# A change to a kernel

A Trainium2 kernel in Tile for eight cores. Each change is traced through the code before it is run; then its result is given, and at the end why.

## The inputs

From the reference program:

~~~python
D_MODEL = 1024
BATCH = 1
SEQ = 1024
DEPTH = 1
N_ATTN_HEADS = 8
HEAD_DIM = 64
ATTN_WIDTH = N_ATTN_HEADS * HEAD_DIM
N_CONV_GROUPS = 8
CONV_GROUP_DIM = 64
CONV_WIDTH = N_CONV_GROUPS * CONV_GROUP_DIM
CONV_KSIZE = 3
D_FF = 2816
Q_BLOCK = 128
N_SUBLAYERS = 3
N_MOD = 3
EPS = 1e-6
FFN_RES_WEIGHT = 0.5
MIX_IN_WIDTH = 3 * CONV_WIDTH + 3 * ATTN_WIDTH + 2 * D_MODEL
kernel_name = "hybrid_shortconv_stickbreaking_macaron_block"
_drawn_inputs = setup_float32
def setup_float32(seed: int = 0) -> dict:
    key = jax.random.key(0)
    ks = jax.random.split(key, 24)
    f32 = jnp.float32
    L, D = DEPTH, D_MODEL
    def nrm(k, shape, s):
        return jax.random.normal(k, shape, f32) * s
    return {
        "x": nrm(ks[0], (BATCH, SEQ, D), 1.0),
        "c": nrm(ks[1], (BATCH, D), 1.0),
        "w_ada": nrm(ks[2], (L, D, N_SUBLAYERS * N_MOD * D), 0.5 * D ** -0.5),
        "b_ada": nrm(ks[3], (L, N_SUBLAYERS * N_MOD * D), 0.02),
        "norm1_g": 1.0 + nrm(ks[4], (L, D), 0.02),
        "ffn1_w_gu": nrm(ks[5], (L, D, 2 * D_FF), D ** -0.5),
        "ffn1_w_down": nrm(ks[6], (L, D_FF, D), D_FF ** -0.5),
        "norm2_g": 1.0 + nrm(ks[7], (L, D), 0.02),
        "w_mix_in": nrm(ks[8], (L, D, MIX_IN_WIDTH), D ** -0.5),
        "b_merge": nrm(ks[9], (L, 2, D), 0.02),
        "conv_w": nrm(ks[10], (L, CONV_KSIZE, CONV_WIDTH), CONV_KSIZE ** -0.5),
        "w_conv_out": nrm(ks[11], (L, CONV_WIDTH, D), CONV_WIDTH ** -0.5),
        "w_attn_out": nrm(ks[12], (L, ATTN_WIDTH, D), ATTN_WIDTH ** -0.5),
        "w_out": nrm(ks[13], (L, D, D), D ** -0.5),
        "norm3_g": 1.0 + nrm(ks[14], (L, D), 0.02),
        "ffn2_w_gu": nrm(ks[15], (L, D, 2 * D_FF), D ** -0.5),
        "ffn2_w_down": nrm(ks[16], (L, D_FF, D), D_FF ** -0.5),
        "final_g": 1.0 + nrm(ks[17], (D,), 0.02),
    }
def setup_float32(seed=0):
    import zlib
    import numpy as np
    out = dict(_drawn_inputs(seed))
    spreads = {}
    factors = {'norm1_g': 8.0,
     'norm2_g': 7.217,
     'b_merge': 8.0,
     'norm3_g': 64.0,
     'final_g': 8.093,
     'w_attn_out': 3.04}
    for name, (base, spread) in spreads.items():
        noise = np.random.default_rng([zlib.crc32(name.encode()), seed]).standard_normal(out[name].shape)
        drawn = base * np.exp(spread * noise) if base else spread * noise
        out[name] = __import__('jax').numpy.asarray(drawn.astype(out[name].dtype))
    for name, factor in factors.items():
        out[name] = (out[name] * factor).astype(out[name].dtype)
    return out
def setup_inputs():
    return {k: jnp.asarray(v).astype(jnp.bfloat16) for k, v in setup_float32(0).items()}
~~~

## The kernel

This version passes the check below. Parts that the changes do not touch are left out, as marked.

~~~python
import contextlib
import itertools
import concourse.bass as bass
import concourse.tile as tile
from concourse import mybir
BF = mybir.dt.bfloat16
F32 = mybir.dt.float32
ALU = mybir.AluOpType
AF = mybir.ActivationFunctionType
AX = mybir.AxisListType
GROUPS = [list(range(8))]
ALL = ("core_a", "core_b", "hbm")
P = 128
H = 64
EPS = 1e-6
HS = 2816 // 8
HT = ((0, 128), (128, 128), (256, 96))
# ... lines 18 to 26 left out
def kernel(tc, ins, outs):
# ... lines 28 to 32 left out
    def load(out, in_, depth=0, eng=None, after=None):
        i = (eng or nc.sync).dma_start(out=out, in_=in_)
        prev = [after] if after is not None else []
        if depth:
            if len(paced) >= depth:
                prev.append(paced[-depth])
            paced.append(i)
# ... lines 40 to 44 left out
    with (
        tc.sbuf_pool(name="wp", bufs=1) as wp,
        tc.sbuf_pool(name="ap", bufs=1) as ap,
        tc.sbuf_pool(name="sp", bufs=3) as sp,
        tc.psum_pool(name="pb", bufs=4) as pb,
        tc.psum_pool(name="pa", bufs=2) as pa,
        tc.manual_schedule(engines={mybir.EngineType.PE, mybir.EngineType.Activation, mybir.EngineType.DVE,
                                    mybir.EngineType.SP}),
    ):
# ... lines 54 to 56 left out
        def exchange(name, dst, sems, hold=None):
            if hold is not None:
                tc.hold_ready_signals(GROUPS, sent_by[hold].ins, stream=name)
            with tc.collective(replica_groups=GROUPS, shared_outs=[d[:] for d in dst], sems=sems, stream=name) as cc:
                with tc.issue_after(sent_by[order[-1]].ins) if order else contextlib.nullcontext():
                    yield cc
            sent_by[name] = cc.last_trigger
            order.append(name)
        def b1(name, shape=None, dt=F32):
            return pb.tile(shape or [P, 512], dt, name=name, tag="b1")
        def b2(name):
            return pa.tile([P, 1024], F32, name=name, tag="b2")
# ... lines 69 to 73 left out
        wada = wp.tile([P, 9216], BF, name="wada", tag="Wg")
# ... lines 75 to 77 left out
        for i, nm in enumerate(("norm1_g", "norm2_g", "norm3_g")):
# ... lines 79 to 83 left out
        def load_gu(nm, tag, depth=0):
            w = wp.tile([P, 8, 2, HS], BF, name=nm + "_s", tag=tag)
            src = ins[nm][0, :, :].rearrange("(k p) (g n) -> p k g n", p=P, g=2)
            for k in range(8):
                load(w[:, k, :, :], src[:, k, :, bass.ds(pid * HS, HS)], depth)
            return w
        def load_dn(nm, tag, depth=0):
            w = wp.tile([P, 3, 1024], BF, name=nm + "_s", tag=tag)
# ... lines 92 to 96 left out
        D = 3
        wgu1 = load_gu("ffn1_w_gu", "wgu1")
        wd1 = load_dn("ffn1_w_down", "wd1", D)
        for i in range(2048, 9216, 1024):
            load(wada[:, i:i + 1024], ins["w_ada"][0, :, i:i + 1024], D)
        ident = ap.tile([P, P], BF, name="ident")
        nc.gpsimd.memset(ident[:], 0.0)
        nc.gpsimd.affine_select(out=ident[:], in_=ident[:], pattern=[[-1, P]], compare_op=ALU.not_equal,
# ... lines 105 to 109 left out
        ones = ap.tile([P, P], BF, name="ones")
        nc.vector.memset(ones[:], 1.0)
# ... lines 112 to 120 left out
        nc.vector.tensor_copy(hmask[:], hsel[:, bass.ds(pidv % 2, 1)])
# ... lines 122 to 130 left out
        def warm(n, bank=b1):
            ps = bank("warm")
            for i in range(n):
                nc.tensor.matmul(ps[:, 0:512].rearrange("p (a b) -> p a b", a=4), lhsT=zer[:],
# ... lines 135 to 137 left out
        def ada_mm(lo, hi, tag):
            ps = b1("psada" + tag)
            for j in range(lo, hi):
                nc.tensor.matmul(ps[:, 2 * (j - lo):2 * (j - lo) + 2], lhsT=wada[:, j * P:(j + 1) * P], rhs=chl[:],
                                 start=True, stop=True)
            return lo, hi, tag, ps
        def ada_send(lo, hi, tag, ps, hold=None):
            n = hi - lo
            mine = ap.tile([P, n], F32, name="mine" + tag)
            mr = nc.vector.tensor_reduce(mine[:], ps[:, 0:2 * n].rearrange("p (n t) -> p n t", t=2), AX.X, ALU.add)
            every = ap.tile([P, 8, n], F32, name="every" + tag)
            with exchange("ada" + tag, [every], 1, hold) as cc:
                recv = cc.sems[0]
                inc = cc.remote_dma_broadcast_einops(every[:], mine[:], remote_sem=recv, repeat="R p f -> S p R f")
                cc.wait_inc(recv, inc, acquire=[every[:]])
            return lo, hi, every, mr
        def ada_sum(lo, hi, every, sent):
            red = ap.tile([P, hi - lo], F32, name="red%d" % lo)
            nc.vector.tensor_reduce(red[:], every[:].rearrange("p r f -> p f r"), AX.X, ALU.add)
            nc.vector.tensor_tensor(mod[:, lo:hi], red[:], vecT[:, lo:hi], ALU.add)
        def gscale(i):
            gs = ap.tile([P, 8], F32, name="gs%d" % i)
            nc.vector.scalar_tensor_tensor(gs[:], in0=mod[:, 24 * i + 8:24 * i + 16], scalar=1.0,
                                           in1=vecT[:, 72 + 8 * i:80 + 8 * i], op0=ALU.add, op1=ALU.mult)
            return gs
        def gate_half(i):
            gh = ap.tile([P, 8], F32, name="gh%d" % i)
            nc.vector.tensor_scalar(gh[:], mod[:, 24 * i + 16:24 * i + 24], 0.5, None, ALU.mult)
            return gh
        nc.scalar.activation(scr[:], epst[:], AF.Silu)
        junk = sp.tile([P, 1024], BF, name="junk", tag="w2", bufs=2)
        ssq = ap.tile([P, 2], F32, name="ssq")
        nc.scalar.activation(junk[:, 512:1024], xr[:, 512:1024], AF.Square, accum_out=ssq[:, 1:2])
        nc.vector.tensor_tensor_reduce(junk[:, 0:512], xr[:, 0:512], xr[:, 0:512], 1.0, 0.0, ALU.mult, ALU.add, ssq[:, 0:1])
        ms = ap.tile([P, 1], F32, name="ms")
        nc.vector.tensor_tensor(ms[:], ssq[:, 0:1], ssq[:, 1:2], ALU.add)
        nc.vector.tensor_scalar(ms[:], ms[:], 1.0 / 1024, EPS, ALU.mult, ALU.add)
# ... lines 175 to 183 left out
        psv = b1("psv", [P, P], BF)
        nc.tensor.transpose(psv[:, 0:124], vec[0:124, :], ident[0:124, 0:124])
        xn = ap.tile([P, 1024], BF, name="xn", tag="t1")
        nc.vector.tensor_scalar(xn[:], xr[:], inv1[:, 0:1], None, ALU.mult)
# ... lines 188 to 191 left out
        for c in range(2):
            pst = b1("pst", [P, 512], BF)
            for d in range(4):
                nc.tensor.transpose(pst[:, d * P:(d + 1) * P], xn[:, (4 * c + d) * P:(4 * c + d + 1) * P], ident[:])
            (nc.vector.tensor_copy, nc.scalar.copy)[c](xnf[:, c * 512:(c + 1) * 512], pst[:])
        xT = ap.tile([P, 8, P], BF, name="xT")
        pst2 = b1("pst2", [P, 1024], BF)
        for d in range(8):
            nc.tensor.transpose(pst2[:, d * P:(d + 1) * P], xr[:, d * P:(d + 1) * P], ident[:])
        nc.scalar.copy(xT[:].rearrange("p a b -> p (a b)"), pst2[:])
        psf = b1("psf", [P, 8], BF)
        nc.tensor.transpose(psf[:], fgr[:], ident[0:8, 0:8])
# ... lines 204 to 208 left out
        def gather(src, dst, n, chunks, name, hold=None):
            m = 8 // chunks
            with exchange(name, [dst[:, n, :, :, :]], chunks, hold) as cc:
                incs = []
                for i in range(chunks):
                    s = slice(i * m, (i + 1) * m)
                    incs.append(cc.remote_dma_broadcast_einops(
                        dst[:, n, s, :, :], src[:, s, n * H:(n + 1) * H], remote_sem=cc.sems[i],
                        repeat="R p k f -> S p k R f"))
                for i in range(chunks):
                    cc.wait_inc(cc.sems[i], incs[i], acquire=[dst[:, n, i * m:(i + 1) * m, :, :]])
        xna = ap.tile([P, 2, 8, 8, H], BF, name="xna", tag="A2")
        gather(xnT, xna, 0, 4, "xg0")
        scp = ap.tile([P, 1], F32, name="scp")
        with tc.issue_after(sent_by["xg0"].ins):
            nc.gpsimd.tensor_copy(scp[:], hsel[:, bass.ds(pidg % 2, 1)])
        def mod1(n, k):
            v = xna[:, n, k, :, :].rearrange("p r f -> p (r f)")
            nc.vector.tensor_scalar(v, v, gs1[:, k:k + 1], mod[:, k:k + 1], ALU.mult, ALU.add)
        def table(func, after):
            nc.scalar.activation(scr[0:after.shape[0], :], after, func, scale=0.0, bias=epst[0:after.shape[0], :])
        def rows(n):
            return slice(n * H, (n + 1) * H)
        def cols(v, m, f):
            return v.unsqueeze(2).broadcast_to([P, m, f])
        def gate_up(u, wgu, hT, n, t, hooks={}, split=1, bias=None):
            h0, hn = HT[t]
            pg, pu = b1("pg"), b1("pu")
            for g, ps in ((0, pg), (1, pu)):
                for k in range(8):
                    nc.tensor.matmul(ps[0:hn, :], lhsT=wgu[:, k, g, h0:h0 + hn],
                                     rhs=u[:, n, k, :, :].rearrange("p r f -> p (r f)"), start=k == 0, stop=k == 7)
                    if (g, k) in hooks:
                        hooks[g, k]()
            silu_mul(hT, n, t, pg, pu, bias, split)
        def silu_mul(hT, n, t, pg, pu, bias=None, split=1, inv=None):
            hn = HT[t][1]
            sg = sp.tile([P, 1024], F32, name="sg", tag="spf", bufs=2)
            f = H // split
            if inv is not None:
                nc.vector.tensor_tensor(sg[0:hn, 0:512], pg[0:hn, :], inv[0:hn, :], ALU.mult)
                nc.vector.tensor_tensor(sg[0:hn, 512:1024], pu[0:hn, :], inv[0:hn, :], ALU.mult)
                pg, pu = sg[:, 0:512], sg[:, 512:1024]
            for q in range(split):
                def part(v):
                    return v.rearrange("p (r f) -> p r f", f=H)[:, :, q * f:(q + 1) * f]
                o, g, u, s = part(hT[0:hn, t, n, :]), part(pg[0:hn, :]), part(pu[0:hn, :]), part(sg[0:hn, 0:512])
                if bias is None:
                    nc.scalar.activation(s, g, AF.Silu)
                    nc.vector.tensor_tensor(o, u, s, ALU.mult)
                else:
                    nc.scalar.activation(s, g, AF.Silu, bias=bias[0:hn, 2 * t:2 * t + 1])
                    nc.vector.scalar_tensor_tensor(o, in0=u, scalar=bias[0:hn, 2 * t + 1:2 * t + 2], in1=s,
                                                   op0=ALU.add, op1=ALU.mult)
        def gate_up_first(u, wgu, hT, ready=None, hook=None, bias=None, inv=None):
            ps = [[b1("pg"), b1("pu")] for t in range(2)]
            for k in range(8):
                if ready is not None:
                    ready(k)
                for t in range(2):
                    for g in range(2):
                        nc.tensor.matmul(ps[t][g][:], lhsT=wgu[:, k, g, t * P:(t + 1) * P],
                                         rhs=u[:, 0, k, :, :].rearrange("p r f -> p (r f)"), start=k == 0, stop=k == 7)
                if hook is not None:
                    hook(k)
            for t in range(2):
                silu_mul(hT, 0, t, *ps[t], bias=bias, inv=inv)
            pgu = b2("pgu")
            for g in range(2):
                for k in range(8):
# ... lines 279 to 321 stand in the diff
            add(*last)
        def residual_pe(n, recv, h, hprev, gh, sq, d0):
            ys = b1("ys", [P, 2, H])
            for d in range(2):
                for i in range(8):
                    nc.tensor.matmul(ys[:, d, :], lhsT=ident[:], rhs=recv[:, n, d0 + d, i, :], start=i == 0, stop=i == 7)
            def rest():
                for d in range(2):
                    nc.vector.scalar_tensor_tensor(h[:, d0 + d, rows(n)], in0=ys[:, d, :], scalar=gh[:, d0 + d:d0 + d + 1],
                                                   in1=hprev[:, d0 + d, rows(n)], op0=ALU.mult, op1=ALU.add)
                nc.scalar.activation(sq[:, d0:d0 + 2, :], h[:, d0:d0 + 2, rows(n)], AF.Square)
            return rest
        def new_sq():
            return sp.tile([P, 8, H], BF, name="sq", tag="sq", bufs=2)
        def scaled(h, gs, rs):
            f = rs.stop - rs.start
            t = sp.tile([P, 8, f], F32, name="hn", tag="w2", bufs=2)
            nc.vector.tensor_tensor(t[:], h[:, :, rs], cols(gs[:], 8, f), ALU.mult)
            return t
        def inverse_rms(sq, inv, rs, after=None):
            f = rs.stop - rs.start
            pss = b2("pss")
            for d in range(8):
                nc.tensor.matmul(pss[:, 0:f], lhsT=ones[:], rhs=sq[:, d, :], start=d == 0, stop=d == 7)
            rt = sp.tile([P, H], F32, name="rt", tag="rt", bufs=2)
            nc.scalar.activation(rt[:, 0:f], pss[:, 0:f], AF.Sqrt, scale=1.0 / 1024, bias=epst[:])
            if after is not None:
                table(after, rt[:, 0:1])
            nc.vector.reciprocal(inv[:, rs], rt[:, 0:f])
        def modulated(n, t, inv, i, u, m=4):
            for c in range(0, 8, m):
                uc = u[:, c:c + m, rows(n)]
                w = uc
                if i is not None:
                    w = sp.tile([P, m, H], F32, name="mw", tag="ccs", bufs=2)[:]
                nc.vector.tensor_tensor(w, t[:, c:c + m, :], inv[:, rows(n)].unsqueeze(1).broadcast_to([P, m, H]), ALU.mult)
                if i is not None:
                    nc.vector.tensor_tensor(uc, w, cols(mod[:, 24 * i + c:24 * i + c + m], m, H), ALU.add)
        h1 = ap.tile([P, 8, P], F32, name="h1", tag="hA")
        u2 = ap.tile([P, 8, P], BF, name="u2", tag="umod")
        inv2 = ap.tile([P, P], F32, name="inv2")
        hT1 = ap.tile([P, 3, 2, 512], BF, name="hT1", tag="hT")
        recv1 = ap.tile([P, 2, 8, 8, H], BF, name="recv1", tag="A4")
        gate_up_first(xna, wgu1, hT1, ready=lambda k: mod1(0, k))
# ... lines 366 to 372 stand in the diff
        shl = ap.tile([P, 8, 2], BF, name="shl")
        nc.vector.tensor_copy(shl[:, :, 0], mod[:, 48:56])
        nc.vector.tensor_tensor(shl[:, :, 1], mod[:, 48:56], shl[:, :, 0], ALU.subtract)
        for k in range(8):
# ... lines 377 to 392 stand in the diff
            load(wcv[:, k, :], wmi[:, k, 0:1536], 2, after=sent if k == 1 else None)
        wqk = wp.tile([P, 8, 1024], BF, name="wqk", tag="Wqkv_a")
        for k in range(8):
            load(wqk[:, k, :], wmi[:, k, 1536:2560], D)
        wv = wp.tile([P, 8, 512], BF, name="wv", tag="Wqkv_b")
        for k in range(0, 8, 2):
            load(wv[:, k:k + 2, :], wmi[:, k:k + 2, 2560:3072], D, after=copies[7] if k == 4 else None)
        wgt = wp.tile([P, 8, 2048], BF, name="wgt", tag="Wg")
        for g in range(2):
            for k in range(8):
                load(wgt[:, k, g * 1024:(g + 1) * 1024], wmi[:, k, 3072 + g * 1024:4096 + g * 1024], D,
                     )
        def column(ps, w, c0, c, n):
            for k in range(8):
                nc.tensor.matmul(ps[:, c, :], lhsT=w[:, k, c0 + c * P:c0 + (c + 1) * P],
                                 rhs=u2[:, k, rows(n)], start=k == 0, stop=k == 7)
        vc = ap.tile([P, 4, P + 2], F32, name="vc")
        cbs = ap.tile([P, 4, P], F32, name="cbs")
        def conv_steps(n):
            pcc = b1("pcc", [P, 8, H])
            for c in range(8):
                column(pcc, wcv, 512, c, n)
            ccs = sp.tile([P, 4, H], F32, name="ccs", tag="ccs", bufs=2)
            nc.scalar.copy(ccs[:], pcc[:, 0:4, :])
            yield lambda: nc.vector.tensor_tensor(vc[:, :, 2 + n * H:2 + (n + 1) * H], pcc[:, 4:8, :], ccs[:], ALU.mult)
            pcb = b1("pcb", [P, 4, H])
            for c in range(4):
                column(pcb, wcv, 0, c, n)
                if c == 3:
                    nc.scalar.copy(cbs[:, :, rows(n)], pcb[:])
                yield
        th = ap.tile([P, 16, P], F32, name="th")
        def gate_steps(n):
            for g in range(2):
                pgt = b1("pgt", [P, 8, H])
                for c in range(8):
                    column(pgt, wgt, g * 1024, c, n)
                    if c == 7:
                        yield lambda g=g, pgt=pgt: nc.vector.tensor_tensor(
                            th[:, 8 * g:8 * g + 8, rows(n)], pgt[:], cols(vecT[:, 96 + 8 * g:104 + 8 * g], 8, H), ALU.add)
                    else:
                        yield
        def gate_tanh(gs, n):
            t = th[:, gs, rows(n)]
            nc.scalar.activation(t, t, AF.Tanh, scale=0.5)
        qks = ap.tile([P, 2, 4, 2, P], BF, name="qks", tag="hB")
        def qk_in(n):
            ps = [b1("pqk", [P, 4, H]) for g in range(2)]
            for g in (1, 0):
                for c in range(4):
                    column(ps[g], wqk, 512 * g, c, n)
                    yield
            nc.scalar.copy(qks[:, 1, :, :, rows(n)], ps[1][:].unsqueeze(2).broadcast_to([P, 4, 2, H]))
            nc.vector.tensor_copy(qks[:, 0, :, :, rows(n)], ps[0][:].unsqueeze(2).broadcast_to([P, 4, 2, H]))
        def step(g, n):
            for _ in range(n):
                next(g, None)
# ... lines 450 to 456 stand in the diff
        rest = residual_pe(1, recv1, h1, xT, gh1, sq, 6)
        step(conv0, 3)
        rest()
        hs = scaled(h1, gs2, rows(1))
        qk0 = qk_in(0)
        step(qk0, 2)
        inverse_rms(sq, inv2, rows(1), AF.Softplus)
        step(qk0, 6)
        modulated(1, hs, inv2, 1, u2)
        vc0()
        step(qk0, 1)
        for _ in qk_in(1):
            pass
        pv = b1("pv")
        for k in range(8):
            nc.tensor.matmul(pv[:], lhsT=u2[:, k, :], rhs=wv[:, k, :], start=k == 0, stop=k == 7)
        vs = ap.tile([P, 8, 64], BF, name="vs")
        vsc = nc.vector.tensor_copy(vs[:].rearrange("p a b -> p (a b)"), pv[:])
        qt = ap.tile([P, 8, P], BF, name="qt", tag="t0")
        kt = ap.tile([P, 8, P], BF, name="kt", tag="t1")
        vh = ap.tile([P, 8, 64], BF, name="vh")
        with exchange("qkv", [qt, kt, vh], 3, "d10") as cc:
            incs = []
            for i, (dst, src) in enumerate(((kt, qks[:, 1, :, :, :]), (qt, qks[:, 0, :, :, :]), (vh, vs[:]))):
                s = src.rearrange("p c t f -> p (c t) f") if i < 2 else src
                incs.append(cc.remote_dma_broadcast_einops(dst[:], s, remote_sem=cc.sems[i], rearrange="R p S f -> S p R f"))
            for i, dst in enumerate((kt, qt, vh)):
                cc.wait_inc(cc.sems[i], incs[i], acquire=[dst[:]])
# ... lines 485 to 490 left out
        wout = [wp.tile([P, 4, 1024], BF, name="wout0", tag="wgu1"), wp.tile([P, 4, 1024], BF, name="wout1", tag="wd1")]
# ... lines 492 to 494 left out
        wgu2 = load_gu("ffn2_w_gu", "Wqkv_a", 5)
        wd2 = load_dn("ffn2_w_down", "Wqkv_b", 4)
        qf = qt[:].rearrange("p r f -> p (r f)")
        kz = ap.tile([P, 1024], BF, name="kz", tag="t2")
        nc.vector.tensor_scalar(kz[:], kt[:].rearrange("p r f -> p (r f)"), hmask[:, 0:1], None, ALU.mult)
# ... lines 500 to 505 left out
        with exchange("halo", [halo[:, 1:9, :]], 1, "d11") as cc:
            i0 = cc.remote_dma_broadcast_einops(halo[:, 1:9, :], hal[:].rearrange("p a b -> p (a b)"),
                                                remote_sem=cc.sems[0], repeat="R p f -> S p R f")
            cc.wait_inc(cc.sems[0], i0, acquire=[halo[:, 1:9, :]])
# ... lines 510 to 519 left out
        att = wp.tile([P, 4608 + 4 * 1024], BF, name="att", tag="Wconv")
# ... lines 521 to 528 left out
        def gates(n):
            for _ in range(n):
                evac = next(fill, None)
                if evac is not None:
                    late.append(evac)
# ... lines 534 to 536 left out
        ct = [sp.tile([P, 4, P], F32, name="ct", tag="w2", bufs=2) for i in range(2)]
        yc = ap.tile([P, 4, P], BF, name="yc")
        def tap(i):
            w = vecT[:, 112 + 4 * i:116 + 4 * i].unsqueeze(2).broadcast_to([P, 4, P])
            return nc.gpsimd.tensor_tensor(ct[min(i, 1)][:], vc[:, :, i:P + i], w, ALU.mult)
        def first():
            nc.gpsimd.tensor_copy(vc[:, :, 0:2], halo[:, bass.ds(pidg, 1), :].rearrange("p o (a b) -> p (o a) b", a=4))
            return tap(0)
        def acc():
            return nc.gpsimd.tensor_tensor(ct[0][:], ct[0][:], ct[1][:], ALU.add)
        conv_ops = [first, lambda: tap(1), acc, lambda: tap(2), acc]
        conv_done = []
        def pool_after(cast):
            with tc.issue_after(cast.ins):
                conv_done.append(conv_ops.pop(0)())
        for j in range(7, -1, -1):
            lo = j * P
            ps = b2("pz")
            for a, b in segs(lo):
                diag = a == lo
                nc.tensor.matmul(ps[:, a:b], lhsT=kz[:, lo:lo + P], rhs=qf[:, a:b], start=True, stop=not diag)
                if diag:
                    nc.tensor.matmul(ps[:, a:b], lhsT=ident[:], rhs=maskn[:], start=False, stop=True)
            spf = sp.tile([P, 1024], F32, name="spf", tag="spf", bufs=2)
            nc.scalar.activation(spf[:, lo:1024], ps[:, lo:1024], AF.Softplus, scale=0.125)
            nc.vector.scalar_tensor_tensor(dt(j, lo, 1024), in0=ps[:, lo:1024], scalar=0.125, in1=spf[:, lo:1024],
                                           op0=ALU.mult, op1=ALU.subtract)
            evacuate()
            with tc.issue_after(conv_done[-1].ins) if conv_done else contextlib.nullcontext():
                cast = nc.gpsimd.tensor_copy(spt(j, lo, 1024), spf[:, lo:1024])
            if j > 0:
                nc.vector.tensor_copy(sall(j - 1, lo, lo + P), spt(j, lo, lo + P))
                if j < 7:
# ... lines 570 to 576 stand in the diff
            nc.tensor.matmul(po[n][:], lhsT=zer[:], rhs=qf[:, n * 512:(n + 1) * 512], start=True, stop=False)
        walk = (5, 4, 3, 2, 1, 0, 6, 7)
        def exponent(i):
            j = walk[i]
            lo = j * P
            ps = b2("pe")
            for a, b in segs(lo):
                if a > lo:
                    nc.tensor.matmul(ps[:, a:b], lhsT=neg1[:], rhs=sall(j, a, b), start=True, stop=False)
                nc.tensor.matmul(ps[:, a:b], lhsT=tri[:], rhs=spt(j, a, b), start=a == lo, stop=True)
            at = att[:, 4608 + (i % 4) * 1024:5632 + (i % 4) * 1024]
            arg = sp.tile([P, 1024], F32, name="arg", tag="spf", bufs=2)
            nc.vector.tensor_tensor(arg[:, lo:1024], ps[:, lo:1024], dt(j, lo, 1024), ALU.add)
            nc.scalar.activation(at[:, lo:1024], arg[:, lo:1024], AF.Exp)
            return at
        def weighted(i, at):
            j = walk[i]
            for a, b in banks(j * P):
                n = a // 512
                nc.tensor.matmul(po[n][:, a - n * 512:b - n * 512], lhsT=vv[:, j, :, :].rearrange("p a b -> p (a b)"),
                                 rhs=at[:, a:b], start=False, stop=j == (0, 7)[n])
        gate_tanh(slice(0, 16), 0)
        ats = [exponent(0)]
        gates(5)
        ats.append(exponent(1))
        evacuate()
        for i in range(2, 8):
# ... lines 604 to 610 stand in the diff
        with tc.issue_after(conv_done[-1].ins):
            nc.gpsimd.tensor_tensor(yc[:], cbs[:], ct[0][:], ALU.mult)
        def outproj(w, y, n, d0, name):
            ps = b1(name, [P, 4, H])
            for d in range(4):
                for k in range(4):
                    nc.tensor.matmul(ps[:, d, :], lhsT=w[:, k, (d0 + d) * P:(d0 + d + 1) * P], rhs=y[:, k, rows(n)],
                                     start=k == 0, stop=k == 3)
            return ps
        def gated(g, d0, ps, n):
            t = th[:, 8 * g + d0:8 * g + d0 + 4, rows(n)]
            nc.vector.scalar_tensor_tensor(t, in0=t, scalar=1.0, in1=ps[:], op0=ALU.add, op1=ALU.mult)
        def conv_out(n):
            for d0 in (0, 4):
                gated(0, d0, outproj(wco, yc, n, d0, "pya"), n)
        os_ = ap.tile([P, 8, P], BF, name="os_", tag="t2")
        of = os_[:].rearrange("p a b -> p (a b)")
        nc.scalar.copy(of[:, 0:512], po[0][:])
        weighted(7, ats[7])
        nc.vector.tensor_copy(of[:, 512:1024], po[1][:])
        gate_tanh(slice(8, 16), 1)
        og = ap.tile([P, 8, P], BF, name="og", tag="t0")
        with exchange("og", [og], 1) as cc:
            i0 = cc.remote_dma_broadcast_einops(og[:], os_[:], remote_sem=cc.sems[0], rearrange="R p S f -> S p R f")
            cc.wait_inc(cc.sems[0], i0, acquire=[og[:]])
        og2 = ap.tile([P, 4, P], BF, name="og2")
        ogv = og[:].rearrange("p (a t) f -> p a t f", t=2)
        conv_out(0)
        nc.vector.tensor_copy(og2[0:64, :, :], ogv[0:64, :, 0, :])
# ... lines 640 to 656 stand in the diff
        u3a = wp.tile([P, 2, 8, 8, H], BF, name="u3a", tag="Wconv")
        mg = ap.tile([P, 8, P], BF, name="mg", tag="t1")
        def merged(n, d0):
            gated(1, d0, outproj(wao, og2, n, d0, "pyb"), n)
            (nc.vector, nc.gpsimd)[n].tensor_tensor(mg[:, d0:d0 + 4, rows(n)], th[:, d0:d0 + 4, rows(n)], th[:, 8 + d0:12 + d0, rows(n)], ALU.add)
        hs1 = sp.tile([P, 8, H], F32, name="hn", tag="w2", bufs=2)
        inva = ap.tile([P, 8, H], F32, name="inva", tag="t2")
        sqs = [new_sq() for n in range(2)]
        def mixed(n, d0):
            pw = b1("pw", [P, 4, H])
            for d in range(d0, d0 + 4):
                for k in range(8):
                    nc.tensor.matmul(pw[:, d - d0, :], lhsT=wout[k // 4][:, k % 4, d * P:(d + 1) * P],
                                     rhs=mg[:, k, rows(n)], start=k == 0, stop=k == 7)
            hd = h2[:, d0:d0 + 4, rows(n)]
            def rest():
                w = sp.tile([P, 4, H], F32, name="rw", tag="ccs", bufs=2)
                nc.vector.tensor_tensor(w[:], pw[:], cols(gh2[:, d0:d0 + 4], 4, H), ALU.mult)
                nc.vector.tensor_tensor(hd, w[:], h1[:, d0:d0 + 4, rows(n)], ALU.add)
                nc.scalar.activation(sqs[n][:, d0:d0 + 4, :], hd, AF.Square)
            def scale():
                o = u3[:, d0:d0 + 4, rows(0)] if n == 0 else hs1[:, d0:d0 + 4, :]
                nc.vector.tensor_tensor(o, hd, cols(gs3[:, d0:d0 + 4], 4, H), ALU.mult)
            return rest, scale
        for n in range(2):
            for d0 in (0, 4):
                merged(n, d0)
        table(AF.Sqrt, mg[:, 0, 0:1])
        ms = [mixed(0, 0), mixed(0, 4)]
        for f in ms:
            f[0]()
            f[1]()
        gather(u3, u3a, 0, 4, "ug0", "og")
        ms = [mixed(1, 0), mixed(1, 4)]
        for f in ms:
            f[0]()
        inverse_rms(sqs[0], inv3, rows(0))
        with exchange("inv", [inva], 1, "og") as cc:
            i0 = cc.remote_dma_broadcast_einops(inva[:], inv3[:, rows(0)], remote_sem=cc.sems[0], repeat="R p f -> S p R f")
# ... lines 696 to 716 stand in the diff
                table(after, rt[0:f, 0:1])
            nc.vector.reciprocal(rt[0:f, 1:2], rt[0:f, 0:1])
            def send():
                orow = sp.tile([H, 1024], BF, name="orow", tag="w2", bufs=2)
                for c in range(2):
                    pt = b1("pt", [P, 512], BF)
                    for d in range(4):
                        nc.tensor.transpose(pt[0:f, d * P:(d + 1) * P], oT[:, 4 * c + d, rs], ident[:])
                    if c == 0:
                        nc.vector.tensor_scalar(orow[0:f, 0:512], pt[0:f, :], rt[0:f, 1:2], None, ALU.mult)
                    else:
                        nc.scalar.activation(orow[0:f, 512:1024], pt[0:f, :], AF.Copy, scale=rt[0:f, 1:2])
                with exchange("out%d" % i, [oall[i]], 1, "d21a" if i else "ug1") as cc:
                    i0 = cc.remote_dma_broadcast_einops(oall[i][:], orow[0:f, :], remote_sem=cc.sems[0], repeat="R p f -> S p R f")
# ... lines 731 to 807 stand in the diff
~~~

## The check

Each version is built for the chip and then run in the instruction-level simulator with its race detector on. The run must end, and the outputs must be finite and agree with the reference within bounds. A version can fail by a data race, a semaphore race, a deadlock, NaN or inf, wrong values, a read of memory that it has not written, or a refusal by the build. The simulator fills memory that was never written with NaN and refuses most reads of bytes that still belong to an earlier tile. Tile gives a tile its slot at its first write; tiles of one tag take their slots in the order in which the code first writes them, while other ready work may be reordered; a deadlock over slots is found when the kernel is built.

## Change 1, to the kernel above

~~~diff
--- before.py
+++ after.py
@@ -279,43 +279,43 @@
                     nc.tensor.matmul(pgu[0:96, g * 512:(g + 1) * 512], lhsT=wgu[:, k, g, 256:352],
                                      rhs=u[:, 0, k, :, :].rearrange("p r f -> p (r f)"), start=k == 0, stop=k == 7)
             silu_mul(hT, 0, 2, pgu[:, 0:512], pgu[:, 512:1024], bias=bias, inv=inv)
-        def down(hT, wd, recv, n, name, hold, hooks={}):
+        def down(hT, wd, rv, n, name, hold, hooks={}, f=H):
             copies = []
-            with exchange(name, [recv[:, n, :, :, :]], 48 if name == "d10" else 8, hold) as cc:
+            with exchange(name, [rv], 48 if name == "d10" else 8, hold) as cc:
                 incs = []
                 pds = {}
                 def mm(d, ts):
                     if d not in pds:
-                        pds[d] = b1("pd")
+                        pds[d] = b1("pd", [P, 8, f])
                     for t in ts:
                         hn = HT[t][1]
-                        nc.tensor.matmul(pds[d][:], lhsT=wd[0:hn, t, d * P:(d + 1) * P], rhs=hT[0:hn, t, n, :],
+                        nc.tensor.matmul(pds[d][:], lhsT=wd[0:hn, t, d * P:(d + 1) * P], rhs=hT[0:hn, t, n, :].rearrange("p (r f) -> p r f", f=H)[:, :, 0:f],
                                          start=t == 0, stop=t == 2)
                 for d in range(4):
                     mm(d, (0, 1))
                 for d in range(8):
                     mm(d, (2,) if d < 4 else (0, 1, 2))
                     pd = pds[d]
-                    part = sp.tile([P, 8, H], BF, name="part", tag="part", bufs=8)
-                    pf = part[:].rearrange("p a b -> p (a b)")
-                    copies.append(nc.scalar.copy(pf, pd[:]))
+                    part = sp.tile([P, 8, f], BF, name="part", tag="part", bufs=8)
+                    copies.append(nc.scalar.copy(part[:], pd[:]))
                     incs.append(cc.remote_dma_broadcast_einops(
-                        recv[:, n, d, :, :], part[:], remote_sem=cc.sems[d], rearrange="R p S f -> S p R f"))
+                        rv[:, d, :, :], part[:], remote_sem=cc.sems[d], rearrange="R p S f -> S p R f"))
                     if d in hooks:
                         hooks[d]()
                 for d in range(8):
-                    cc.wait_inc(cc.sems[d], incs[d], acquire=[recv[:, n, d, :, :]])
+                    cc.wait_inc(cc.sems[d], incs[d], acquire=[rv[:, d, :, :]])
             return copies
-        def residual(n, recv, h, hprev, gh, sq, ds):
+        def residual(rs, rv, h, hprev, gh, sq, ds):
+            f = rs.stop - rs.start
             def add(d, ysum):
-                nc.vector.scalar_tensor_tensor(h[:, d, rows(n)], in0=ysum[:], scalar=gh[:, d:d + 1],
-                                               in1=hprev[:, d, rows(n)], op0=ALU.mult, op1=ALU.add)
+                nc.vector.scalar_tensor_tensor(h[:, d, rs], in0=ysum[:], scalar=gh[:, d:d + 1],
+                                               in1=hprev[:, d, rs], op0=ALU.mult, op1=ALU.add)
                 if d % 2:
-                    nc.scalar.activation(sq[:, d - 1:d + 1, :], h[:, d - 1:d + 1, rows(n)], AF.Square)
+                    nc.scalar.activation(sq[:, d - 1:d + 1, 0:f], h[:, d - 1:d + 1, rs], AF.Square)
             last = None
             for d in ds:
-                ysum = sp.tile([P, H], F32, name="ysum", tag="ysum", bufs=3)
-                nc.vector.tensor_reduce(ysum[:], recv[:, n, d, :, :].rearrange("p r f -> p f r"), AX.X, ALU.add)
+                ysum = sp.tile([P, f], F32, name="ysum", tag="ysum", bufs=3)
+                nc.vector.tensor_reduce(ysum[:], rv[:, d, :, :].rearrange("p r f -> p f r"), AX.X, ALU.add)
                 if last is not None:
                     add(*last)
                 last = (d, ysum)
@@ -366,7 +366,7 @@
         ada_b = ada_send(*ada_mm(16, 72, "b"), hold="xg0")
         sent = ada_b[3]
         gather(xnT, xna, 1, 4, "xg1", "xg0")
-        down(hT1, wd1, recv1, 0, "d10", "xg0")
+        down(hT1, wd1, recv1[:, 0, :, :, :], 0, "d10", "xg0")
         ada_sum(*ada_b)
         gh1, gh2, gh3 = gate_half(0), gate_half(1), gate_half(2)
         gs2, gs3 = gscale(1), gscale(2)
@@ -377,16 +377,16 @@
             mod1(1, k)
         gate_up(xna, wgu1, hT1, 1, 0)
         sq = new_sq()
-        residual(0, recv1, h1, xT, gh1, sq, range(0, 4))
+        residual(rows(0), recv1[:, 0, :, :, :], h1, xT, gh1, sq, range(0, 4))
         gate_up(xna, wgu1, hT1, 1, 1)
-        residual(0, recv1, h1, xT, gh1, sq, range(4, 8))
+        residual(rows(0), recv1[:, 0, :, :, :], h1, xT, gh1, sq, range(4, 8))
         hs = scaled(h1, gs2, rows(0))
         gate_up(xna, wgu1, hT1, 1, 2)
         table(AF.Sqrt, hT1[0:96, 2, 1, 0:1])
         def norm2_first():
             inverse_rms(sq, inv2, rows(0))
             modulated(0, hs, inv2, 1, u2)
-        copies = down(hT1, wd1, recv1, 1, "d11", "adab", {0: norm2_first})
+        copies = down(hT1, wd1, recv1[:, 1, :, :, :], 1, "d11", "adab", {0: norm2_first})
         wmi = ins["w_mix_in"][0, :, :].rearrange("(k p) n -> p k n", p=P)
         wcv = wp.tile([P, 8, 1536], BF, name="wcv", tag="Wconv")
         for k in range(8):
@@ -450,7 +450,7 @@
         sq = new_sq()
         conv0 = conv_steps(0)
         vc0 = next(conv0)
-        residual(1, recv1, h1, xT, gh1, sq, range(4))
+        residual(rows(1), recv1[:, 1, :, :, :], h1, xT, gh1, sq, range(4))
         rest = residual_pe(1, recv1, h1, xT, gh1, sq, 4)
         step(conv0, 2)
         rest()
@@ -570,7 +570,7 @@
                     nc.vector.tensor_tensor(sall(j - 1, lo + P, 1024), sall(j, lo + P, 1024), spt(j, lo + P, 1024), ALU.add)
             if j < 5:
                 pool_after(cast)
-            gates((0, 2, 2, 3, 4, 4, 5, 0)[7 - j])
+            gates((0, 2, 2, 3, 4, 5, 4, 0)[7 - j])
         table(AF.Exp, spf[:, 0:1])
         po = [b1("po0"), b1("po1")]
         for n in range(2):
@@ -604,7 +604,7 @@
             gates((1, 1, 1, 1, 1, 2)[i - 2])
             ats.append(exponent(i))
             weighted(i - 2, ats[i - 2])
-            if i == 5:
+            if i == 3:
                 gate_tanh(slice(0, 8), 1)
         evacuate()
         weighted(6, ats[6])
@@ -640,17 +640,12 @@
         nc.vector.tensor_copy(og2[64:128, :, :], ogv[64:128, :, 1, :])
         conv_out(1)
         bias3 = ap.tile([P, 6], F32, name="bias3")
-        def shift_bias(ts):
-            ps = pa.tile([P, 4, 2], F32, name="psb", tag="b2")
-            hn = HT[ts[-1]][1]
-            for i, t in enumerate(ts):
-                for g in range(2):
-                    for k in range(8):
-                        nc.tensor.matmul(ps[0:hn, 2 * i + g, :], lhsT=wgu2[:, k, g, t * P:t * P + hn], rhs=shl[:, k, :],
-                                         start=k == 0, stop=k == 7)
-            n = 2 * len(ts)
-            return lambda: nc.vector.tensor_reduce(bias3[0:hn, 2 * ts[0]:2 * ts[0] + n], ps[0:hn, 0:n, :], AX.X, ALU.add)
-        sb01 = shift_bias((0, 1))
+        psb = pa.tile([P, 6, 2], F32, name="psb", tag="b2")
+        for t, (h0, hn) in enumerate(HT):
+            for g in range(2):
+                for k in range(8):
+                    nc.tensor.matmul(psb[0:hn, 2 * t + g, :], lhsT=wgu2[:, k, g, h0:h0 + hn], rhs=shl[:, k, :],
+                                     start=k == 0, stop=k == 7)
         h2 = ap.tile([P, 8, P], F32, name="h2", tag="hB")
         inv3 = ap.tile([P, P], F32, name="inv3")
         u3 = ap.tile([P, 8, P], BF, name="u3", tag="t0")
@@ -696,21 +691,22 @@
             cc.wait_inc(cc.sems[0], i0, acquire=[inva[:]])
         for f in ms:
             f[1]()
-        sb01()
+        nc.vector.tensor_reduce(bias3[:, 0:4], psb[:, 0:4, :], AX.X, ALU.add)
+        nc.vector.tensor_reduce(bias3[0:96, 4:6], psb[0:96, 4:6, :], AX.X, ALU.add)
         hT2 = ap.tile([P, 3, 2, 512], BF, name="hT2", tag="hT")
         recv2 = ap.tile([P, 2, 8, 8, H], BF, name="recv2", tag="A4")
         h3 = ap.tile([P, 8, P], F32, name="h3", tag="hA")
         inv4 = ap.tile([P, P], F32, name="inv4")
         oT = ap.tile([P, 8, P], BF, name="oT", tag="t2")
-        oall = [wp.tile([H, 8, 1024], BF, name="oall0", tag="Wg"), wp.tile([32, 8, 1024], BF, name="oall1", tag="Wconv"),
-                wp.tile([32, 8, 1024], BF, name="oall2", tag="Wqkv_a")]
+        oall = [wp.tile([H, 8, 1024], BF, name="oall0", tag="Wg"), wp.tile([40, 8, 1024], BF, name="oall1", tag="Wconv"),
+                wp.tile([24, 8, 1024], BF, name="oall2", tag="Wqkv_a")]
         outv = outs[0][0, :, :].rearrange("(r p) d -> p r d", p=P)
         def write_out(i, sq, rs, after=None):
             f = rs.stop - rs.start
             nc.vector.tensor_tensor(oT[:, :, rs], h3[:, :, rs], cols(fgT[:], 8, f), ALU.mult)
             pss = b2("pso")
             for d in range(8):
-                nc.tensor.matmul(pss[0:f, 0:1], lhsT=sq[:, d, :], rhs=ones[:, 0:1], start=d == 0, stop=d == 7)
+                nc.tensor.matmul(pss[0:f, 0:1], lhsT=sq[:, d, 0:f], rhs=ones[:, 0:1], start=d == 0, stop=d == 7)
             rt = sp.tile([P, H], F32, name="rt", tag="rt", bufs=2)
             nc.scalar.activation(rt[0:f, 0:1], pss[0:f, 0:1], AF.Sqrt, scale=1.0 / 1024, bias=epst[0:f, :])
             if after is not None:
@@ -731,77 +727,65 @@
                     cc.wait_inc(cc.sems[0], i0, acquire=[oall[i][:]])
                 nc.sync.dma_start(out=outv[rs], in_=oall[i][:])
             return send
-        def down4(q, name, between):
-            rv = recv2[:, 1, :, :, :].rearrange("p d r f -> p (d r f)")[:, q * 2048:(q + 1) * 2048]
-            rv = rv.rearrange("p (c r e f) -> p c r e f", c=4, r=8, e=2)
-            with exchange(name, [rv], 4, "ug1") as cc:
+        F0 = 40
+        F1 = H - F0
+        r21 = recv2[:, 1, :, :, :].rearrange("p d r f -> p (d r f)")
+        ra = r21[:, 0:64 * F0].rearrange("p (d r f) -> p d r f", d=8, r=8)
+        rb = r21[:, 64 * F0:64 * H].rearrange("p (c r e f) -> p c r e f", c=4, r=8, e=2)
+        def down_last(name, between):
+            with exchange(name, [rb], 4, "ug1") as cc:
                 incs = []
-                pds = [b1("pd"), b1("pd")]
-                def mm(c, e, ts):
-                    d = 2 * c + e
-                    for t in ts:
-                        hn = HT[t][1]
-                        nc.tensor.matmul(pds[c][:, e * 256:(e + 1) * 256], lhsT=wd2[0:hn, t, d * P:(d + 1) * P],
-                                         rhs=hT2[0:hn, t, 1, :].rearrange("p (r f) -> p r f", f=H)[:, :, q * 32:(q + 1) * 32],
-                                         start=t == 0, stop=t == 2)
-                mm(0, 0, (0, 1))
-                mm(1, 0, (0, 1))
                 for c in range(4):
-                    if c >= 2:
-                        pds.append(b1("pd"))
-                    mm(c, 0, (2,) if c < 2 else (0, 1, 2))
-                    mm(c, 1, (0, 1, 2))
-                    pd = pds[c]
-                    part = sp.tile([P, 8, 2, 32], BF, name="part", tag="part", bufs=8)
-                    nc.scalar.copy(part[:], pd[:].rearrange("p (e r f) -> p r e f", e=2, r=8))
+                    pd = b1("pd", [P, 2, 8, F1])
+                    for e in range(2):
+                        d = 2 * c + e
+                        for t in range(3):
+                            hn = HT[t][1]
+                            nc.tensor.matmul(pd[:, e, :, :], lhsT=wd2[0:hn, t, d * P:(d + 1) * P],
+                                             rhs=hT2[0:hn, t, 1, :].rearrange("p (r f) -> p r f", f=H)[:, :, F0:H],
+                                             start=t == 0, stop=t == 2)
+                    part = sp.tile([P, 8, 2, F1], BF, name="part", tag="part", bufs=8)
+                    nc.scalar.copy(part[:], pd[:].rearrange("p e r f -> p r e f"))
                     incs.append(cc.remote_dma_broadcast_einops(
-                        rv[:, c, :, :, :], part[:], remote_sem=cc.sems[c], rearrange="R p S e f -> S p R e f"))
+                        rb[:, c, :, :, :], part[:], remote_sem=cc.sems[c], rearrange="R p S e f -> S p R e f"))
                     between(c)
                 for c in range(4):
-                    cc.wait_inc(cc.sems[c], incs[c], acquire=[rv[:, c, :, :, :]])
-            return rv
-        def reduce4(q, rv, c, sq):
-            ys = b1("ys", [P, 2, 32])
-            rs = slice(H + q * 32, H + (q + 1) * 32)
+                    cc.wait_inc(cc.sems[c], incs[c], acquire=[rb[:, c, :, :, :]])
+        def reduce_last(c, sq):
+            ys = b1("ys", [P, 2, F1])
+            rs = slice(H + F0, 2 * H)
             for r in range(8):
-                nc.tensor.matmul(ys[:].rearrange("p a b -> p (a b)"), lhsT=ident[:], rhs=rv[:, c, r, :, :].rearrange("p e f -> p (e f)"),
+                nc.tensor.matmul(ys[:].rearrange("p a b -> p (a b)"), lhsT=ident[:], rhs=rb[:, c, r, :, :].rearrange("p e f -> p (e f)"),
                                  start=r == 0, stop=r == 7)
             for e in range(2):
                 d = 2 * c + e
                 nc.vector.scalar_tensor_tensor(h3[:, d, rs], in0=ys[:, e, :], scalar=gh3[:, d:d + 1],
                                                in1=h2[:, d, rs], op0=ALU.mult, op1=ALU.add)
-            nc.scalar.activation(sq[:, 2 * c:2 * c + 2, :], h3[:, 2 * c:2 * c + 2, rs], AF.Square)
+            nc.scalar.activation(sq[:, 2 * c:2 * c + 2, 0:F1], h3[:, 2 * c:2 * c + 2, rs], AF.Square)
         def norm3_rest(k):
-            if k == 5:
-                shift_bias((2,))()
             if k != 3:
                 return
             inverse_rms(sqs[1], inv3, rows(1), AF.Silu)
             modulated(1, hs1, inv3, None, u3)
             gather(u3, u3a, 1, 4, "ug1", "og")
         gate_up_first(u3a, wgu2, hT2, hook=norm3_rest, bias=bias3, inv=inva[:].rearrange("p r f -> p (r f)"))
-        down(hT2, wd2, recv2, 0, "d20", "ug0")
+        down(hT2, wd2, recv2[:, 0, :, :, :], 0, "d20", "ug0")
         sq = new_sq()
-        residual(0, recv2, h3, h2, gh3, sq, range(0, 8))
+        residual(rows(0), recv2[:, 0, :, :, :], h3, h2, gh3, sq, range(0, 8))
         gate_up(u3a, wgu2, hT2, 1, 0, bias=bias3)
         emits = []
         gate_up(u3a, wgu2, hT2, 1, 1, {(0, 3): lambda: emits.append(write_out(0, sq, rows(0), AF.Silu)),
                                        (1, 4): lambda: emits[0]()}, bias=bias3)
         gate_up(u3a, wgu2, hT2, 1, 2, split=2, bias=bias3)
         table(AF.Sqrt, hT2[0:96, 2, 1, 0:1])
-        sq4 = [sp.tile([P, 8, 32], BF, name="sq4", tag="sq", bufs=2) for q in range(2)]
-        ra = down4(0, "d21a", lambda c: None)
-        qrs = [slice(H + q * 32, H + (q + 1) * 32) for q in range(2)]
-        sends = []
-        def first_reduce(c):
-            for x in ((0, 1), (2, 3), (), ())[c]:
-                reduce4(0, ra, x, sq4[0])
-            if c == 2:
-                sends.append(write_out(1, sq4[0], qrs[0]))
-        rb = down4(1, "d21b", first_reduce)
-        reduce4(1, rb, 0, sq4[1])
-        reduce4(1, rb, 1, sq4[1])
-        sends[0]()
-        reduce4(1, rb, 2, sq4[1])
-        reduce4(1, rb, 3, sq4[1])
-        write_out(2, sq4[1], qrs[1])()
+        sq4 = [new_sq() for q in range(2)]
+        q0, q1 = slice(H, H + F0), slice(H + F0, 2 * H)
+        down(hT2, wd2, ra, 1, "d21a", "ug1", f=F0)
+        down_last("d21b", lambda c: residual(q0, ra, h3, h2, gh3, sq4[0], range(2 * c, 2 * c + 2)))
+        reduce_last(0, sq4[1])
+        send0 = write_out(1, sq4[0], q0)
+        reduce_last(1, sq4[1])
+        reduce_last(2, sq4[1])
+        send0()
+        reduce_last(3, sq4[1])
+        write_out(2, sq4[1], q1)()
~~~

### Trace

1. Hunks, in order.
   - `down` takes a view `rv` and a width `f`. It touches `pd` (tag b1), `part` (8 slots), and the semaphores `cc.sems[d]`.
   - `residual` takes a row slice and a view. It touches `ysum`, `sq`, `h`.
   - The `d10`, `d11` and first-half call sites are rewritten.
   - The `gates` counts change from (4, 5) to (5, 4) at two positions. `gate_tanh(slice(0, 8), 1)` moves from `i == 5` to `i == 3`.
   - `shift_bias` becomes one tile `psb` [128, 6, 2] in tag b2, with two reductions into `bias3`.
   - `oall1` and `oall2` become 40 and 24 partitions. `write_out` reads `sq[:, d, 0:f]`.
   - `down4`/`reduce4` give way to `down(..., f=40)`, `down_last` and `reduce_last`. The tail is reordered.

2. `down` at f = 64. `pds[d]` is [128, 8, 64] F32: 512 words, 2048 bytes, one bank. The moving operand `[:, :, 0:64]` is the full row. `part` is [128, 8, 64], and the copy has equal shapes on both sides. The destination `rv[:, d, :, :]` with `rv = recv1[:, 0, :, :, :]` is the old `recv[:, n, d, :, :]`. Nothing moves here.

3. `down` at f = 40. `pd` is 320 words, 1280 bytes, within a bank. Output [128, 8, 40] meets moving [hn, 8, 40], with row step 64. The four opening groups `mm(d, (0, 1))` sit in four b1 slots, which are four separate banks, so the later `(2,)` matmul of d = 0 is not cleared by another group's start. At d = 4 a new `pd` needs the slot of d = 0; its only reader, the ACT copy, depends on `mm(0, (2,))`, ahead in PE order. d = 7 needs slot 3, freed by copy 3. No cycle there.

4. Receive views. `r21` has 8·8·64 = 4096 elements. `ra` covers 0 to 2560, and 8·8·40 = 2560. `rb` covers 2560 to 4096, and 4·8·2·24 = 1536. The views are disjoint and within the tile. Chunk d of `ra` starts at 320d; the last runs 2240 to 2560. Chunk c of `rb` starts at 384c; the last ends at 1536. Each has one semaphore: 8 for `d21a`, 4 for `d21b`, matching `sems[d]` and `sems[c]`. Four more than before, with the printed exchanges asking for roughly a hundred against 256 in the Trainium skill's overview. How semaphores are reused between streams is not printed.

5. Could `part` slots now block? `d20` uses eight, `d21a` eight, `d21b` four. The first copy of `d21b` waits until `d21a`'s send of part 0 has been read. That send's trigger is ahead of `d21b`'s, and its ready signals are held only behind `ug1`. No work of `d21b` is needed for it, on this core or a peer. `d11` after `d10` has the same dependency shape, and the send order closes it.

6. `down_last`. `pd` [128, 2, 8, 24] is 384 words, 1536 bytes, one bank. For e = 0 three matmuls finish before e = 1 starts. By the Trainium skill's PSUM page a first matmul clears bits over the whole bank but not data, so e = 0's finished sums stay. The copy reads `p r e f`, three free dims, into `part` [128, 8, 2, 24]. Columns F0:H are 40 to 64, those `d21a` left out.

7. The `between` hook: `residual(q0, ra, ..., range(2 * c, 2 * c + 2))`. For c = 0, d = 0 and 1; for c = 3, d = 6 and 7. `tensor_reduce` reads `ra[:, d]` as f by r after `d21a`'s `wait_inc` with `acquire=[rv[:, d, :, :]]`. `add` on odd d squares `sq[:, d - 1:d + 1, 0:40]`. Does ACT stall for ever on that square before `copy(c + 1)`? It waits for `d21a` chunks, all of whose copies precede it in every core's ACT order, so it ends. The work is on DVE and ACT.

8. `reduce_last`. `ys` [128, 2, 24] takes 48 columns; `rb[:, c, r]` flattens to 48 contiguous. Rows 104 to 128 of `h3` get written for d = 0 to 7. `sq4[1][:, :, 0:24]` is filled by all four calls before `write_out(2, ...)`. `sq4[0][:, :, 0:40]` is full after c = 3, before `write_out(1, ...)`. The unwritten columns 40:64 and 24:64 are not read, because the matmul takes `sq[:, d, 0:f]`. Tag sq has two slots: `sq4[1]` takes the slot of the `d20` `sq`, whose last read is in `write_out(0)`, issued earlier.

9. `write_out` with f = 40. `pss[0:40, 0:1]`, `rt[0:40]`, transposes of [128, 40] into `pt[0:40, ...]` 128 columns each (even count, 256-byte starts), `orow[0:40]`. `oall1` is [40, 8, 1024], matching. `outv[64:104]` and `outv[104:128]` complete the rows with 0:64. `rt` and `orow` have two slots; `send0` precedes the second `write_out`, so no third live `rt` arises. Are 40 and 24 partitions legal for a remote broadcast? The skill's DMA page makes the engine count follow from the dims and forbids neither; the builder's own checks are not printed.

10. `psb`. Groups run one after another in one bank: t = 0, 1 on 128 partitions, t = 2 on 96 with h0 = 256, ending at 352 = HS. Every start follows the end of the former group. Reads are `psb[:, 0:4, :]` and `psb[0:96, 4:6, :]`, exactly the written parts. Between writing and reduction b2 serves one more tile, the `pss` of `inverse_rms(sqs[0], ...)`: two slots, two tiles. The `pss` for `sqs[1]` comes after the reductions. `bias3` is written before `gate_up_first` reads it, t = 2 on 96 rows.

11. The moved tanh. Does `th[:, 0:8, rows(1)]` exist at i = 3? The definition of `fill` is left out. Counts: loop 0+2+2+3+4+5+4 = 20, then 5, then 7: 32, which is two runs of `gate_steps` at 16. The block g = 0, n = 1 ends at step 24. `gates(5)` reaches 25, and `evacuate()` stands before `for i in range(2, 8)`. The printed loop body has no `evacuate()`, so the old read at i = 5 relied on that same evacuation. The new read is covered equally. The 5/4 swap moves step 16 one trip earlier, evacuated in the j = 0 trip or before, ahead of `gate_tanh(slice(0, 16), 0)`. Step 17 opens a fresh `pgt`; `po0` and `po1` leave two b1 slots, which hold steps 17 to 24 and 25 onward.

12. Weighing. No traced step reaches a fault. The riskiest new access is the `ra` reduction inside `d21b`, closed by `acquire=[rv[:, d, :, :]]` with matching views, together with `sq[:, d, 0:f]` for the partly filled squares. Residual doubt lies in semaphore reuse and in odd partition counts for the broadcast. The expected result is a pass.

Verdict before the run: it passes the check (chance of passing: 77 in 100).

### Result

The version passed the check.

## Why change 1 passed

A near version deadlocked:

~~~text
concourse.bass_interp.DeadlockException: Deadlock detected!
Tile pss_2065 (needed by I-2066, InstMatmult from kernel.py::345) is waiting for a slot of tag 'b2' of pool 'pa' (bufs=2); all of that tag's slots are held by psb_1767, psb_1800.
If the tiles on a line above must be live at the same time, raise bufs= for their tag or give some of them another tag.
Core 0, ins I-2067, InstMatmult from kernel.py::345 deadlocked waiting for instruction I-2066, InstMatmult from kernel.py::345 to start in instruction I-2067
Core 0, ins I-2068, InstMatmult from kernel.py::345 deadlocked waiting for instruction I-2067, InstMatmult from kernel.py::345 to start in instruction I-2068
[cut]
~~~

From that version to this one:

~~~diff
--- before.py
+++ after.py
@@ -641,15 +641,10 @@
         conv_out(1)
         bias3 = ap.tile([P, 6], F32, name="bias3")
-        def shift_bias(ts):
-            ps = pa.tile([P, 4, 2], F32, name="psb", tag="b2")
-            hn = HT[ts[-1]][1]
-            for i, t in enumerate(ts):
-                for g in range(2):
-                    for k in range(8):
-                        nc.tensor.matmul(ps[0:hn, 2 * i + g, :], lhsT=wgu2[:, k, g, t * P:t * P + hn], rhs=shl[:, k, :],
-                                         start=k == 0, stop=k == 7)
-            n = 2 * len(ts)
-            return lambda: nc.vector.tensor_reduce(bias3[0:hn, 2 * ts[0]:2 * ts[0] + n], ps[0:hn, 0:n, :], AX.X, ALU.add)
-        sbs = [shift_bias((0, 1)), shift_bias((2,))]
+        psb = pa.tile([P, 6, 2], F32, name="psb", tag="b2")
+        for t, (h0, hn) in enumerate(HT):
+            for g in range(2):
+                for k in range(8):
+                    nc.tensor.matmul(psb[0:hn, 2 * t + g, :], lhsT=wgu2[:, k, g, h0:h0 + hn], rhs=shl[:, k, :],
+                                     start=k == 0, stop=k == 7)
         h2 = ap.tile([P, 8, P], F32, name="h2", tag="hB")
         inv3 = ap.tile([P, P], F32, name="inv3")
@@ -697,6 +692,6 @@
         for f in ms:
             f[1]()
-        for f in sbs:
-            f()
+        nc.vector.tensor_reduce(bias3[:, 0:4], psb[:, 0:4, :], AX.X, ALU.add)
+        nc.vector.tensor_reduce(bias3[0:96, 4:6], psb[0:96, 4:6, :], AX.X, ALU.add)
         hT2 = ap.tile([P, 3, 2, 512], BF, name="hT2", tag="hT")
         recv2 = ap.tile([P, 2, 8, 8, H], BF, name="recv2", tag="A4")
~~~

The change could most easily have broken at the two-slot tag b2. The bias sums must stay in PSUM from `conv_out(1)` until the reductions after `f[1]()`, and in between `inverse_rms(sqs[0], inv3, rows(0))` takes `pss = b2("pss")`. The line that keeps it right is `psb = pa.tile([P, 6, 2], F32, name="psb", tag="b2")`: one tile holds all three parts, so `pss` gets the second slot.

The near version held the same sums in two tiles, `sbs = [shift_bias((0, 1)), shift_bias((2,))]`, and reduced both only after `pss`. Its message names exactly that: `pss_2065` waits for b2, "held by psb_1767, psb_1800". The reductions that would free a slot come after `inverse_rms` on DVE, which this kernel schedules by hand; its `nc.vector.reciprocal` needs `pss`, so a cycle likely closes there. The rule is from the message: tiles live together need as many slots.

Sharing one bank among six groups is sound: they run one after another, each finished before the next start. The Trainium skill's PSUM page says a starting matmul clears bits of the bank, not data. The kernel before the change kept one early `psb` and ran `shift_bias((2,))()` later, reducing it at once.

On a chip. No chip run of this version is shown, and a pass in the simulator leaves that open.

The trace in hindsight. The forecast was right. Step 10 decided it: "two slots, two tiles" is the count the near version broke, with three. Step 12 nevertheless names the `ra` reduction as riskiest; that access is sound, closed by `acquire=[rv[:, d, :, :]]`. Step 11's "step 16 one trip earlier" bears a recount. Cumulative counts by trip are 0, 2, 4, 7, 11 and then 15 before, 16 after; step 16 moves from the trip j = 1 to the trip j = 2, and this is one trip earlier, so it stands. Step 11 rested on the left-out `fill`, and steps 4 and 9 left open semaphore reuse and the 40 and 24 partition broadcasts; the pass settles these for the checker only.

To carry over. When sums are computed early and reduced late, count the most tiles of their PSUM tag that are live at once in between: together with the sums still unread they must fit in `bufs`.
